# A change to a kernel

A Trainium2 kernel in Tile. Each change is traced through the code before it is run; then its result is given, and at the end why.

## The inputs

From the reference program:

~~~python
D_MODEL = 1024
BATCH = 1
SEQ = 1024
DEPTH = 1
CHUNK = 64
Q_BLOCK = 128
HEAD_DIM_A = 64
N_HEADS_A = D_MODEL // (2 * HEAD_DIM_A)
ATTN_WIDTH = N_HEADS_A * 2 * HEAD_DIM_A
ROPE_THETA = 10000.0
POOL_WINDOWS = (2, 4, 8, 16)
POOL_GROUPS = len(POOL_WINDOWS)
POOL_WIDTH = D_MODEL // 2
POOL_GROUP_DIM = POOL_WIDTH // POOL_GROUPS
N_BRANCHES = 2
IN_WIDTH = 3 * ATTN_WIDTH + POOL_WIDTH + N_BRANCHES * D_MODEL
SPLIT_POINTS = (ATTN_WIDTH, 2 * ATTN_WIDTH, 3 * ATTN_WIDTH, 3 * ATTN_WIDTH + POOL_WIDTH)
N_GROUPS = 4
EXPERTS_PER_GROUP = 8
N_EXPERTS = N_GROUPS * EXPERTS_PER_GROUP
TOP_K = 2
EXPERT_FF = D_MODEL // 2
MOE_BLOCK = 256
LN_EPS = 1e-5
RMS_EPS = 1e-5
ALPHA = (2.0 * DEPTH) ** 0.25
BETA = (8.0 * DEPTH) ** -0.25
NEG_INF = -1e30
kernel_name = 'hybrid_diffattn_pool_hmoe_deepnorm'
_first_inputs = setup_inputs
_narrow_inputs = setup_inputs
~~~

The reference program's inputs, by name, type and shape:

~~~text
x: float32 [1, 1024, 1024]
positions: int32 [1, 1024]
w_in: float32 [1, 1024, 5632]
gate_bias: float32 [1, 2048]
lam_vecs: float32 [1, 4, 64]
subln_gain: float32 [1, 128]
w_pool: float32 [1, 4, 128, 128]
pool_scale: float32 [1, 512]
w_branch_a: float32 [1, 1024, 1024]
w_branch_b: float32 [1, 512, 1024]
w_out: float32 [1, 1024, 1024]
ln1_gain: float32 [1, 1024]
ln1_bias: float32 [1, 1024]
w_router_group: float32 [1, 1024, 4]
b_router_group: float32 [1, 4]
w_router_expert: float32 [1, 1024, 32]
b_router_expert: float32 [1, 32]
w_gate_up: float32 [1, 32, 1024, 1024]
w_down: float32 [1, 32, 512, 1024]
ln2_gain: float32 [1, 1024]
ln2_bias: float32 [1, 1024]
~~~

## The kernel

This version passes the check below. Parts that the changes do not touch are left out, as marked.

~~~python
import math
from collections import deque
from contextlib import ExitStack
from functools import partial
import numpy as np
import concourse.bass as bass
import concourse.tile as tile
from concourse import mybir
F32 = mybir.dt.float32
F32R = mybir.dt.float32r
BF = mybir.dt.bfloat16
I32 = mybir.dt.int32
AF = mybir.ActivationFunctionType
OP = mybir.AluOpType
AX = mybir.AxisListType
IO = bass.IndirectOffsetOnAxis
DRAM = bass.MemoryType.DRAM
PSUM = bass.MemoryType.PSUM
T = 1024
D = 1024
NH = 8
NE = 32
CAP = 96
NBLK = -(-T // CAP)
ROWS = NBLK * CAP
MAXB = 2 * T // CAP
ALPHA = 2.0 ** 0.25
LAMBDA_INIT = 0.8 - 0.6 * math.exp(-0.3 * 0)
EPS = 1e-5
MAGIC = 1.5 * 2.0 ** 23
NEG = -1e30
BIG = 1e30
RS_BITS, RS_C, RS_K = float(0x5F1FFFF9), 2.38924456, 1 / 0.703952253
PE_N = 0.4167
LN2 = math.log(2.0)
W_BUFS = 5
NS = 15
NS2 = 9
NM = 3
M_AT = (13, 16, 17)
PRE = 5
MOE_ENG = ()
WH_BUFS = 5
XT_BUFS = 1
HT_BUFS = 1
Y_BUFS = 2
NXG = 4
COUNT_AT = 1
ROPE_POOL = (1,)
SQ_HI = 1
SQ_LO = 1
MEAN_LAG = 1
B = tuple(2300.0 + 550.0 * i for i in range(8))
FR = (0.5, 0.25, 0.25)
S5_LATE = ((32, "turn", 6),)
S5 = {
    1: (),
    2: ((13, "turn", 0), (15, "route", 0)),
    3: ((1, "turn", 1), (3, "route", 1), (8, "places", 0), (11, "turn", 2), (13, "place", 0), (13, "route", 2), (14, "places", 1)),
    4: ((2, "place", 1), (4, "places", 2), (10, "turn", 3), (10, "place", 2), (12, "route", 3)),
    5: ((3, "places", 3), (10, "turn", 4), (10, "place", 3), (12, "route", 4)),
    7: ((3, "places", 4), (10, "turn", 5), (10, "place", 4), (12, "route", 5), (21, "places", 5), (26, "place", 5)) + S5_LATE,
}
S5_END = (("logits", 6), ("route", 6), ("turn", 7), ("weights", 6), ("logits", 7), ("route", 7), ("places", 6), ("weights", 7), ("place", 6), ("places", 7), ("place", 7))
Y_OUT = (6, 7)
COMB = ()
M4 = 4
LN2_ORDER = tuple(range(8))
DVE_STATS = (0, 4)
LN2_LAST = 7
C_ID = 0
C_IOTA, C_FREQ, C_RCNT, C_P, C_DOWN, C_PAY, C_N = 128, 224, 225, 241, 242, 250, 314
P_GB, P_SUB, P_PS, P_N = 0, 16, 17, 21
def constants():
# ... lines 75 to 78 left out
    c[:, C_FREQ] = np.tile(freq, 4)
# ... lines 80 to 86 left out
def table():
    t = np.zeros((NE, NBLK, CAP, 4), np.float32)
    t[..., 0] = 4 * T
    t[..., 1] = T + np.arange(NE)[:, None, None] // 8 * CAP + np.arange(CAP)
    return t.reshape(NE * ROWS, 4)
def body(tc, ctx, A, out):
    nc = tc.nc
    PE, ACT, DVE, POOL, SP = nc.tensor, nc.scalar, nc.vector, nc.gpsimd, nc.sync
    cp = ctx.enter_context(tc.tile_pool(name="cp", bufs=1))
    S = ctx.enter_context(tc.tile_pool(name="S", bufs=NS))
    smp = tc.tile_pool(name="sm", bufs=1)
    sm = smp.__enter__()
    dr = ctx.enter_context(tc.tile_pool(name="dr", bufs=1, space=DRAM))
    uid = [0]
    ph3 = tc.tile_pool(name="ph3", reuse_waits="tile", bufs=1)
    ph = {"ph3": ph3.__enter__()}
    def nm(s):
        uid[0] += 1
        return f"{s}{uid[0]}"
    def slot(shape, dt, name):
        return S.tile([128] + shape, dt, name=nm(name), tag="S", bufs=NS)
    def slot2(shape, dt, name):
        return ph["S2"].tile([128] + shape, dt, name=nm(name), tag="S2", bufs=NS2)
    def raw4(shape, name="raw", dt=F32):
        return sm.tile([128] + shape, dt, name=nm(name), tag="raw4", bufs=2)
    def st(shape, name="st", dt=F32):
        return sm.tile([128] + shape, dt, name=nm(name), tag="st", bufs=8)
    def os_(shape, name="os", dt=F32):
        return ph["ph3"].tile([128] + shape, dt, name=nm(name), tag="os" if len(shape) < 2 else "os2", bufs=6 if len(shape) < 2 else 1)
    def tiny(shape, name, dt=F32, bufs=2):
        return (ph["S2"] if "S2" in ph else sm).tile([128] + shape, dt, name=nm(name), tag="t_" + name, bufs=bufs)
    def r(ap):
        return ap.bitcast(F32)
    def split(hi, lo, src):
        ACT.copy(hi, src)
        DVE.tensor_sub(lo, src, r(hi))
    def rsqrt_steps(y, x, q):
        return [
            lambda: (ACT.activation(y, x.bitcast(I32), AF.Exp, scale=-0.5 * LN2 / 2 ** 23, bias=rs_b),
                     ACT.activation(q, y, AF.Square)),
            lambda: (DVE.tensor_mul(x, x, q), DVE.scalar_tensor_tensor(q, x, -4.2, x, op0=OP.add, op1=OP.mult)),
            lambda: (DVE.scalar_tensor_tensor(q, q, 7.0, x, op0=OP.add, op1=OP.mult),
                     DVE.scalar_tensor_tensor(y, q, -7.0, y, op0=OP.add, op1=OP.mult)),
        ]
    def mm3(ps, a, b, start, stop):
        PE.matmul(ps, a[0], b[0], start=start, stop=False)
        PE.matmul(ps, a[0], b[1], start=False, stop=False)
        PE.matmul(ps, a[1], b[0], start=False, stop=stop)
    cst = cp.tile([128, C_N], F32, name="cst")
    par = cp.tile([128, P_N], F32, name="par")
    ident = cst[:, C_ID:C_ID + 128]
    eps = cp.tile([128, 1], F32, name="eps")
    DVE.memset(eps, EPS)
    rs_b = cp.tile([128, 1], F32, name="rs_b")
    DVE.memset(rs_b, 0.5 * LN2 * (127 - 0.0430))
    gain8 = cp.tile([128, 1], F32, name="gain8")
    neglam = cp.tile([128, 1], F32, name="neglam")
    RQ = [dr.tile([4, 32, 6, T], F32, name=f"RQ{p}") for p in range(4)]
    RK = [dr.tile([4, 32, 4, T], F32, name=f"RK{p}") for p in range(4)]
    RV = [dr.tile([2, T, 256], F32, name=f"RV{p}") for p in range(4)]
    OT = [dr.tile([128, 2, T], F32, name=f"OT{h}") for h in range(6)]
    Z = [dr.tile([128, T], F32, name=f"Z{m}") for m in range(8)]
    G0 = [dr.tile([128, T], F32, name=f"G0{m}") for m in range(8)]
    X1 = dr.tile([T, D], F32, name="X1")
    Y = dr.tile([T + 4 * CAP, D], F32, name="Y")
    TAB = dr.tile([NE * ROWS, 4], F32, name="TAB")
    order = A["order"]
    where = {k: i for i, k in enumerate(order)}
    n_half = 2 * where["wo", 0] + W_BUFS
    raws, halves = {}, {}
    state = {"conv": 0, "fill": 0.0}
    def w_load(i):
        if i < len(order) and i not in raws:
            raws[i] = raw4([1024], "wraw")
            SP.dma_start(raws[i], A["w1"][i])
    def w_ahead(n):
        while state["conv"] < min(n, n_half):
            j = state["conv"]
            w_load(j // 2)
            t = sm.tile([128, 2, 512], F32R, name=nm("w"), tag="w", bufs=W_BUFS)
            split(t[:, 0], t[:, 1], raws[j // 2][:, 512 * (j % 2):512 * (j % 2) + 512])
            halves[j] = t
            state["conv"] = j + 1
            if j % 2:
                w_load(j // 2 + 1)
                w_load(j // 2 + 2)
    def wt(key, j):
        i = 2 * where[key] + j
        w_ahead(i + 1)
        return halves[i].rearrange("p h (a b) -> p h a b", a=2 if key[0] == "v" else 4)
    def w_done(key, j):
        i = 2 * where[key] + j
        halves.pop(i)
        w_ahead(i + 1 + W_BUFS)
    xT = []
    ps1 = tc.tile_pool(name="ps1", reuse_waits="tile", bufs=8, space=PSUM)
    p1 = ps1.__enter__()
    pu = [[p1.tile([128, 512], F32, name=f"pu{m}{h}", tag="u", bufs=8) for h in range(2)] for m in range(4)]
    tabs = slot([2, T], F32, "tabs")
    tt = slot([2, T], F32, "tt")
    pf = slot([2, T], F32, "pf")
    for k in range(8):
        xr = raw4([T], "xr")
        SP.dma_start(xr, A["xT"][k])
        ur = st([512], "ur")
        SP.dma_start(ur, A["wu"][k])
        xt = slot([2, T], F32R, "xT")
        split(xt[:, 0], xt[:, 1], xr)
        xT.append(xt)
        uh, ul = st([512], "uh", F32R), st([512], "ul", F32R)
        split(uh, ul, ur)
        for m in range(4):
            for h in range(2):
                c, t = slice(m * 128, m * 128 + 128), slice(h * 512, h * 512 + 512)
                mm3(pu[m][h], (uh[:, c], ul[:, c]), (xt[:, 0, t], xt[:, 1, t]), k == 0, k == 7)
        if k == 1:
            lam_v = st([256], "lam_v")
            ACT.dma_start(cst, A["cst"])
            ACT.dma_start(par, A["par"])
            ACT.dma_start(lam_v, bass.AP(tensor=A["lam"].tensor, offset=0, ap=[[0, 128], [1, 256]]))
            ACT.dma_start(pf[:, 1].bitcast(I32), bass.AP(tensor=A["pos"].tensor, offset=0, ap=[[0, 128], [1, T]]))
            DVE.tensor_scalar(gain8, par[:, P_SUB:P_SUB + 1], (1.0 - LAMBDA_INIT) * -5.0 / 16, None, op0=OP.mult)
    w_ahead(W_BUFS)
    uT = [slot([2, T], F32, "uT") for _ in range(2)]
    for m in range(4):
        for h in range(2):
            ACT.copy(uT[m // 2][:, m % 2, h * 512:h * 512 + 512], pu[m][h])
    ps1.__exit__(None, None, None)
    DVE.tensor_copy(pf[:, 0], pf[:, 1].bitcast(I32))
    ang, n = pf[:, 0], pf[:, 1]
    DVE.tensor_scalar(ang, pf[:, 0], cst[:, C_FREQ:C_FREQ + 1], None, op0=OP.mult)
# ... lines 218 to 220 left out
    PI = 3.1415925
    for j, shift in ((1, 0.0), (0, 0.25)):
        rr = tt[:, j]
        DVE.tensor_scalar(n, ang, 1.0 / (2 * math.pi), shift, op0=OP.mult, op1=OP.add)
        DVE.tensor_scalar(n, n, MAGIC, MAGIC, op0=OP.add, op1=OP.subtract)
# ... lines 226 to 228 left out
        if shift:
            DVE.tensor_scalar(rr, rr, math.pi / 2, PI, op0=OP.add, op1=OP.min)
            DVE.tensor_scalar(rr, rr, -PI, None, op0=OP.max)
        else:
            DVE.tensor_scalar(rr, rr, PI, -PI, op0=OP.min, op1=OP.max)
        ACT.activation(tabs[:, j], rr, AF.Sin)
# ... lines 235 to 241 left out
    DVE.tensor_scalar(neglam, neglam, LAMBDA_INIT, None, op0=OP.subtract)
    cosT, sinT = tabs[:, 0], tabs[:, 1]
    cur = {"f": 0}
    def F(shape, name="f"):
        n = cur["f"] = cur["f"] + 1
        settle(("f", n - cur["nF"]))
        return cur["F"].tile([128] + shape, F32, name=nm(name), tag="F", bufs=cur["nF"])
    post = deque()
    def later(f, *tags):
        post.append((f, tags))
    soon = deque()
    def tick(n=1):
        while n > 0 and (post or soon):
            if soon:
                soon.popleft()()
            else:
                post.popleft()[0]()
            n -= 1
    def settle(tag=None):
        while any(tag is None or tag in x[1] for x in post):
            tick()
    def g_v(p):
        w = [wt(("v", p, j // 2), j % 2) for j in range(4)]
        for tp in range(4):
            ps = F([2, 256], "pv")
            for s in range(2):
                t = slice((2 * tp + s) * 128, (2 * tp + s) * 128 + 128)
                for k in range(8):
                    ww = w[k // 2]
                    mm3(ps[:, s], (xT[k][:, 0, t], xT[k][:, 1, t]), (ww[:, 0, k % 2], ww[:, 1, k % 2]), k == 0, k == 7)
                    if tp == 3 and s and k % 2:
                        w_done(("v", p, k // 4), k // 2 % 2)
                    if k % 4 == 3:
                        yield 12 * 256 * PE_N
            def done(ps=ps, tp=tp):
                hi, lo = st([2, 256], "vh", F32R), st([2, 256], "vl", F32R)
                split(hi, lo, ps)
                for j, x in enumerate((hi, lo)):
                    SP.dma_start(RV[p][j, tp * 256:tp * 256 + 256].rearrange("(s q) c -> q s c", s=2), r(x))
            later(done, ("f", cur["f"]), ("v", p))
    def rows(ps, key, h, act, last):
        t = slice(h * 512, h * 512 + 512)
        for k in range(8):
            w = wt(key, k // 4)
            mm3(ps, (w[:, 0, k % 4], w[:, 1, k % 4]), (act[k][:, 0, t], act[k][:, 1, t]), k == 0, k == 7)
            if last and k % 4 == 3:
                w_done(key, k // 4)
            if k % 2:
                yield 6 * 512 * PE_N
    def g_qk(p, which):
        R, q = (RQ[p], True) if which == "q" else (RK[p], False)
        for h in range(2):
            t = slice(h * 512, h * 512 + 512)
# ... lines 295 to 297 left out
            fa = ("f", cur["f"])
            yield from rows(pA, ("qk", p, which, 0), h, xT, h)
            def mulA(j, tab, pA=pA, o=o):
                o[j] = st([512], "o")
                DVE.tensor_mul(o[j], pA, tab)
# ... lines 303 to 307 left out
            def mulB(j, tab, pB=pB, o=o):
                x = st([512], "x")
                DVE.tensor_mul(x, pB, tab)
                e = POOL if j in ROPE_POOL and p else DVE
                (e.tensor_add if j else e.tensor_sub)(o[j], o[j], x)
            def out(j, o=o, t=t):
                hi, lo = st([512], "rh", F32R), st([512], "rl", F32R)
                if q:
                    ACT.activation(hi, o[j], AF.Copy, scale=0.125)
                    DVE.scalar_tensor_tensor(lo, o[j], 0.125, r(hi), op0=OP.mult, op1=OP.subtract)
                else:
                    split(hi, lo, o[j])
                for b, x in ((j, hi), (2 + j, lo)) + (((4 + j, hi),) if q else ()):
                    SP.dma_start(R[:, :, b, t].rearrange("j r t -> (j r) t"), r(x))
# ... lines 322 to 371 left out
            def done(ps=ps, t=t):
                o = st([512], "go")
                ACT.activation(o, ps, AF.Identity, bias=par[:, P_GB + m:P_GB + m + 1])
                SP.dma_start(G0[m][:, t], o)
# ... lines 376 to 389 left out
    def run(*gens):
        for g in gens:
            for _ in g:
                tick()
    def load_k(h, m):
        Kt[h, m] = ph["ph3"].tile([128, T], F32R, name=nm("K"), tag="K", bufs=3)
        POOL.dma_start(Kt[h, m], RK[h // 2][2 * (h % 2) + m].rearrange("r b t -> (r b) t"))
    def load_q(h, half):
        Qt[h, half] = slot([2, 2, 512], F32R, "Q")
        b = RQ[h // 2]
        for m in range(2):
            for o in range(2):
                POOL.dma_start(Qt[h, half][:, o, m], b[2 * (h % 2) + m, :, 2 * o:2 * o + 4, half * 512:half * 512 + 512])
    def load_v(h):
        Vt[h] = slot([2, 8, 128], F32R, "V")
        for j in range(2):
            POOL.dma_start(Vt[h][:, j], RV[h // 2][j].rearrange("(k q) c -> q k c", q=128)[:, :, (h % 2) * 128:(h % 2) * 128 + 128])
    Kt, Qt, Vt, oT = {}, {}, {}, {}
    pooled, mixed, sig = [], [], {}
    ps2 = tc.tile_pool(name="ps2", reuse_waits="tile", bufs=8, space=PSUM)
    cur.update(F=ps2.__enter__(), nF=8)
    gp = g_pool()
    for i, _ in enumerate(g_v(0)):
# ... lines 413 to 431 left out
    tri = cp.tile([128, 128], BF, name="tri")
    one = cp.tile([128, 128], BF, name="one")
    cum = cp.tile([128, NE], BF, name="cum")
    first = cp.tile([128, 2, NE], F32, name="first")[:CAP]
    spare = cp.tile([128, 4, 8], F32, name="spare")[:CAP]
    POOL.iota(spare, pattern=[[CAP, 4], [0, 8]], base=T + 1, channel_multiplier=1, allow_small_or_imprecise_dtypes=True)
    DVE.memset(first, 0.0)
    entry = cp.tile([128, 8, 2], I32, name="entry")
# ... lines 440 to 442 left out
    mean_w = cp.tile([128, 128], F32R, name="mean_w")
# ... lines 444 to 446 left out
    ps3 = tc.tile_pool(name="ps3", reuse_waits="tile", bufs=1, space=PSUM)
    p3 = ps3.__enter__()
    cur.update(F=p3, nF=2)
    fq = []
    def fill(ns):
        state["fill"] += ns
        while state["fill"] > 0 and fq:
            try:
                state["fill"] -= next(fq[0])
                tick()
            except StopIteration:
                fq.pop(0)
        if not fq:
            tick(2)
    done = set()
    def tracked(key, g):
        yield from g
        done.add(key)
    def need(key):
        while key not in done:
            fill(500.0)
        settle(key)
        state["fill"] = min(state["fill"], 0.0)
    Pt, stat = {}, {}
    def score(h, i, m):
        W = 128 * (i + 1)
        if m == 0:
            Pt[h, i] = [ph["ph3"].tile([128, T], F32, name=nm("P"), tag="P", bufs=5) for _ in range(2)]
# ... lines 475 to 478 left out
        ps = p3.tile([128, T], F32, name=nm("ps"), tag="S", bufs=2)
# ... lines 480 to 486 left out
    def weigh(h, i):
        W = 128 * (i + 1)
        p, st_ = Pt[h, i], stat[h, i]
        DVE.reciprocal(st_[:, 2:4], st_[:, 2:4])
        DVE.tensor_mul(st_[:, 3:4], st_[:, 3:4], neglam)
        ACT.activation(p[1][:, :W], p[1][:, :W], AF.Copy, scale=st_[:, 3:4])
        if i in COMB:
            ACT.activation(p[0][:, :W], p[0][:, :W], AF.Copy, scale=st_[:, 2:3])
    def combine(h, i):
        W = 128 * (i + 1)
        p, st_ = Pt[h, i], stat.pop((h, i))
        if i in COMB:
            POOL.tensor_add(p[0][:, :W], p[0][:, :W], p[1][:, :W])
            return
        DVE.scalar_tensor_tensor(p[0][:, :W], p[0][:, :W], st_[:, 2:3], p[1][:, :W], op0=OP.mult, op1=OP.add)
    aT = {}
    def transp(h, i, g):
# ... lines 504 to 512 left out
        ps = p3.tile([128, 4, 128], F32, name=nm("tp"), tag="T", bufs=1)
# ... lines 514 to 518 left out
    def av(h, pr):
        while soon:
            tick()
        o = p3.tile([128, 2, 256], F32, name=nm("po"), tag="O", bufs=1)
        n = 2 * pr + 2
        parts = [(0, 0, 0)] + [(n - 1, a, b) for a, b in ((0, 0), (0, 1), (1, 0))] + [(0, 0, 1), (0, 1, 0)]
# ... lines 525 to 531 left out
        def halves_():
            if SQ_HI == 0:
                POOL.tensor_copy(sq[:, 0], q)
            elif SQ_HI == 1:
                ACT.activation(sq[:, 0], o[:, 0], AF.Square)
            else:
                DVE.tensor_copy(sq[:, 0], q)
            (DVE if SQ_LO else POOL).tensor_sub(sq[:, 1], q, r(sq[:, 0]))
        def mean():
            for j in range(2):
                PE.matmul(o[:, 1], mean_w, sq[:, j], start=j == 0, stop=j == 1)
            ACT.activation(x, o[:, 1], AF.Identity, bias=eps)
        def done():
            of = os_([256], "of")
            DVE.scalar_tensor_tensor(of, o[:, 0], gain8, y, op0=OP.mult, op1=OP.mult)
            if h >= 6:
                if pr == 0:
                    oT[h] = slot([2, T], F32R, "oT")
                split(oT[h][:, 0, t], oT[h][:, 1, t], of)
            else:
                hl = [os_([256], "ohl", F32R) for _ in range(2)]
                split(hl[0], hl[1], of)
                for j in range(2):
                    SP.dma_start(OT[h][:, j, t], r(hl[j]))
# ... lines 556 to 607 left out
    s2 = tc.tile_pool(name="S2", reuse_waits="tile", bufs=1)
    ph["S2"] = s2.__enter__()
    mg = {}
    def load_gz(m):
        g, z = slot2([T], F32, "g"), slot2([T], F32, "gz")
        SP.dma_start(g, G0[m])
        SP.dma_start(z, Z[m])
        ACT.activation(g, g, AF.Sigmoid)
        return g, z
    def merged(m, q):
        b = 4 if q < 3 else 2
        if m % b == 0:
            mg[m // b, q] = (slot if q < 3 else slot2)([b, 2, 256], F32R, "mg")
        return mg[m // b, q][:, m % b]
# ... lines 622 to 625 left out
    for m in range(8):
        if m < 7:
            gz[m + 1] = load_gz(m + 1)
        if m == M4:
            ps3.__exit__(None, None, None)
            ps4 = tc.tile_pool(name="ps4", reuse_waits="tile", bufs=8, space=PSUM)
            cur.update(F=ps4.__enter__(), nF=8)
        for h in range(2):
            t = slice(h * 512, h * 512 + 512)
            if m % 3 == 0 or m >= M4:
                ps = F([512], "pa")
            else:
                if h == 0:
                    pa = p3.tile([128, T], F32, name=nm("pa"), tag="S", bufs=2)
                ps = pa[:, t]
            for _ in rows(ps, ("wa", m), h, oT, h):
                pass
            x = st([512], "mt")
            DVE.tensor_mul(x, ps, gz[m][0][:, t])
            DVE.tensor_add(x, x, gz[m][1][:, t])
            for q in range(2):
                d = merged(m, 2 * h + q)
                split(d[:, 0], d[:, 1], x[:, 256 * q:256 * q + 256])
    ps4.__exit__(None, None, None)
    w_ahead(n_half)
    wo = {}
    whole = {}
    for i in range(4, 8):
        whole[i] = slot([2, D], F32R, "wo")
        if i % 2 == 0:
            raw = slot([2, 1024], F32, "wraw")
        raws[where["wo", i]] = raw[:, i % 2]
        SP.dma_start(raw[:, i % 2], A["w1"][where["wo", i]])
    for i in range(8):
        b = where["wo", i]
        for h in range(2):
            k, n = i // 4 * 4 + i % 2 * 2 + h, i // 2 % 2
            c = slice(h * 512, h * 512 + 512)
            if i > 3:
                wo[k, n] = whole[i][:, 0, c], whole[i][:, 1, c]
                split(*wo[k, n], raws[b][:, c])
            elif 2 * b + h in halves:
                wo[k, n] = halves[2 * b + h][:, 0], halves[2 * b + h][:, 1]
            else:
                w_load(b)
                wo[k, n] = st([512], "wo", F32R), st([512], "wo", F32R)
                split(*wo[k, n], raws[b][:, c])
    lnp = [slot2([D], F32, "lnp") for _ in range(2)]
    for j in range(2):
        SP.dma_start(lnp[j], bass.AP(tensor=A["ln"].tensor, offset=j * D, ap=[[0, 128], [1, D]]))
    ps5 = tc.tile_pool(name="ps5", reuse_waits="tile", bufs=1, space=PSUM)
# ... lines 677 to 690 left out
    wr = ph["S2"].tile([128, 8, 36], F32, name="wr")
    br = ph["S2"].tile([128, 36], F32, name="br")
# ... lines 693 to 696 left out
    def turned(x):
        xT1 = raw4([8, 128], "xT1")
        for g in range(2):
            px = p5.tile([128, 4, 128], F32, name=nm("px"), tag="X", bufs=2)
            for k in range(4):
                PE.transpose(px[:, k], x[:, (4 * g + k) * 128:(4 * g + k) * 128 + 128], ident)
            ACT.copy(xT1[:, 4 * g:4 * g + 4], px)
        return xT1
    def logits(xT1):
        pr = p5.tile([128, 512], F32, name=nm("pr"), tag="R", bufs=2)
        for k in range(8):
            PE.matmul(pr[:, :36], xT1[:, k], wr[:, k], start=k == 0, stop=k == 7)
        lg = tiny([36], "lg")
        DVE.tensor_add(lg, pr[:, :36], br)
        return lg, pr
    def route(j, lg, pr):
# ... lines 713 to 717 left out
        ACT.activation(eg, lg[:, 0:4], AF.Exp, bias=ngm, accum_out=sg)
        le, to = lg[:, 4:36].rearrange("p (g e) -> p g e", g=4), lambda v: v[:, :, None].to_broadcast([128, 4, 8])
        mx, f, oh, t = tiny([2, 4], "mx"), tiny([2, 4], "f"), tiny([2, 4, 8], "oh"), tiny([2, 4, 8], "t", bufs=1)
        tg, fg = tiny([4], "tg"), tiny([1], "fg")
# ... lines 722 to 737 left out
        M = tiny([2, NE], "M")
# ... lines 739 to 743 left out
    def weights(j, s, mx, G, eg):
        gm, ngm, sg, me, gp, m1, m2, nm1, e2, w = (s[:, i:i + 1] for i in range(10))
        eq = tiny([2, 4], "eq", bufs=1)
        for k, m in enumerate((m1, m2)):
            DVE.scalar_tensor_tensor(eq[:, k], mx[:, k], 1.0, G, op0=OP.mult, op1=OP.mult, accum_out=m)
        DVE.tensor_reduce(me, eg, AX.X, OP.max)
# ... lines 750 to 753 left out
        DVE.tensor_scalar(w, e2, 1.0, None, op0=OP.add)
# ... lines 755 to 757 left out
    def places(j, M, Ms, pr):
        pp = pr[:, 256:288]
        PE.matmul(pp, tri, Ms, start=True, stop=False)
        PE.matmul(pp, one, cum, start=False, stop=True)
        oh = st([2, CAP + 2 * NE], "ohr")
        at = tiny([2], "at")
# ... lines 764 to 766 left out
        for k in range(2):
            t = tiny([NE], "pt", bufs=1)
            DVE.scalar_tensor_tensor(t, M[:, k], 1.0, pp, op0=OP.mult, op1=OP.mult, accum_out=at[:, k:k + 1])
        for k in range(2):
# ... lines 771 to 773 left out
    def place(j, M, pr, oh, at):
        pf = pr[:CAP, 384:448]
        for k in range(2):
            PE.matmul(pf, oh[:, k, :CAP], oh[:, k, CAP:], start=k == 0, stop=k == 1)
        DVE.tensor_add(first, first, pf.rearrange("p (c e) -> p c e", c=2))
        sf = tiny([2], "sf")
        for k in range(2):
            t = tiny([NE], "pt", bufs=1)
            DVE.scalar_tensor_tensor(t, M[:, k], float(ROWS), cst[:, C_IOTA:C_IOTA + NE], op0=OP.mult, op1=OP.mult,
                                     accum_out=sf[:, k:k + 1])
        DVE.tensor_add(entry[:, j], sf, at)
    def store_rows(j):
        for k in range(2):
            q = POOL.indirect_dma_start(out=TAB, out_offset=IO(ap=entry[:, j, k:k + 1], axis=0), in_=pay[:, j, k], in_offset=None,
                                        bounds_check=NE * ROWS - 1, oob_is_err=False)
            for o in scat:
                tc.declare_no_dep(q.ins, o.ins, reason="other rows of the table")
            scat.append(q)
    tl = [{} for _ in range(8)]
    def begin(j):
        xx = tl[j]["x"] = slot2([D], F32, "xx")
        POOL.dma_start(xx, A["x"][j * 128:j * 128 + 128])
        tl[j]["w"] = [p5.tile([128, 512], F32, name=nm("pw"), tag="W", bufs=4) for _ in range(2)]
        tl[j]["s"] = tiny([12], "bs")
    def mix(j, k, n):
        t = slice((j % 2) * 128, (j % 2) * 128 + 128)
        b = 4 if j < 6 else 2
        d = mg[k // b, j // 2][:, k % b]
        mm3(tl[j]["w"][n], (d[:, 0, t], d[:, 1, t]), wo[k, n], k == 0, k == 7)
    def residual(j, n):
        c, x = slice(n * 512, n * 512 + 512), tl[j]["x"]
        DVE.scalar_tensor_tensor(x[:, c], x[:, c], ALPHA, tl[j]["w"][n], op0=OP.mult, op1=OP.add)
        DVE.bn_stats(tl[j]["s"][:, 6 * n:6 * n + 6], x[:, c])
    def norm(j):
        x = tl[j]["x"]
        layer_norm(tiny, x, tl[j]["s"], x, *lnp)
        POOL.dma_start(X1[j * 128:j * 128 + 128], x)
    def step(what, j):
        if what == "turn":
            x = tl[j]["x"]
            tl[j]["t"] = turned(x)
            y = slot2([D], F32, "yy") if j in Y_OUT else x
            POOL.tensor_scalar(y, x, ALPHA, None, op0=OP.mult)
            POOL.dma_start(Y[j * 128:j * 128 + 128], y)
# ... lines 818 to 827 left out
        elif what == "places":
            tl[j]["p"] = places(j, *tl[j]["m"][:3])
        else:
            place(j, *tl[j]["p"])
            if j < 6:
                store_rows(j)
    with tc.manual_schedule(engines={mybir.EngineType.PE, mybir.EngineType.Activation}):
        for group in ((0, 1), (2,), (3,), (4,), (5,), (6, 7)):
            for j in group:
                begin(j)
            todo = list(S5[group[-1]])
            i = 0
            for n in range(2):
                for j in group:
                    for k in range(8):
                        while todo and todo[0][0] <= i:
                            step(*todo.pop(0)[1:])
                        mix(j, k, n)
                        i += 1
                    if i == 32:
                        for s_ in todo:
                            step(*s_[1:])
                    residual(j, n)
# ... lines 851 to 857 left out
    mo = ctx.enter_context(tc.tile_pool(name="mo", reuse_waits="tile", bufs=1))
    p6p = tc.tile_pool(name="ps6", reuse_waits="tile", bufs=1, space=PSUM)
    p6 = p6p.__enter__()
    def mt(shape, name, dt, bufs):
        return mo.tile([128] + shape, dt, name=nm(name), tag=name, bufs=bufs)
    def rt(shape, name, dt, bufs):
        return mt(shape, name, dt, bufs)[:CAP]
    def pt(shape, name, bufs, rows=128):
        return p6.tile([128] + shape, F32, name=nm(name), tag=name, bufs=bufs)[:rows]
    def extra(shape, name, dt=F32):
        return mo.tile([128] + shape, dt, name=nm(name), tag="M", bufs=NM)
    idx = rt([3, NE], "idx", I32, 1)
    tok, wgt = first[:, 0], first[:, 1]
    def rows_at(c, pad):
        no = rt([NE], "no", F32, 3)
        if isinstance(pad, bass.AP) and pad.shape[1] == NE:
            DVE.scalar_tensor_tensor(no, tok, 0.0, pad, op0=OP.is_equal, op1=OP.mult)
        else:
            DVE.tensor_scalar(no, tok, 0.0, pad, op0=OP.is_equal, op1=OP.mult)
        DVE.scalar_tensor_tensor(idx[:, c], tok, -1.0, no, op0=OP.add, op1=OP.add)
    rows_at(2, pay[:CAP, 0, 0, 3:4])
    xgs = [rt([D], f"xg{i}", F32, 1) for i in range(NXG)]
    def turn_to(n, name):
        return mt([2, n, CAP], name, F32R, {8: XT_BUFS, 4: HT_BUFS}[n])
    def transposed(src, n, name, t=None):
        t = t or turn_to(n, name)
        for g in range(0, n, 4):
            p = pt([4, CAP], "X", 3)
            for k in range(4):
                PE.transpose(p[:, k], src[:, (g + k) * 128:(g + k) * 128 + 128], ident[:CAP, :CAP])
            split(t[:, 0, g:g + 4], t[:, 1, g:g + 4], p)
        return t
    stream = [(e - (c > 3), c) for e in range(NE + 1) for c in range(6) if 0 <= e - (c > 3) < NE]
    expert = [8 * (i % 4) + i // 4 for i in range(NE)]
    pieces = {}
    def ahead(n):
        while len(pieces) < min(n, len(stream)):
            i = len(pieces)
            e, c = stream[i]
            w = slot([4, 512], F32, "we") if i % (NS + NM) not in M_AT else extra([4, 512], "we")
            q = SP.dma_start(w, A["we"][expert[e], c].rearrange("p (k n) -> p k n", k=4))
            tc.keep_in_program_order(q)
            pieces[e, c] = w
    split_ = {}
    def weights_(e, c, g):
        if (e, c, g) in split_:
            return split_[e, c, g]
        ahead(stream.index((e, c)) + 1)
        h = split_[e, c, g] = mt([2, 512], "wh", F32R, WH_BUFS)
        split(h[:, 0], h[:, 1], pieces[e, c][:, g])
        return h
    def product(ps, x, e, c, k0):
        for g in range(4):
            h, k = weights_(e, c, g), k0 + g
            mm3(ps, (x[:, 0, k], x[:, 1, k]), (h[:, 0], h[:, 1]), k == 0, k == (3 if c >= 4 else 7))
    ahead(13)
    ysc = []
    gat = []
    def gather(e):
        x = xgs[e % NXG]
        q = POOL.indirect_dma_start(out=x, out_offset=None, in_=X1, in_offset=IO(ap=idx[:, 2 * (e < NXG), expert[e]:expert[e] + 1], axis=0),
                                bounds_check=T - 1, oob_is_err=False)
        gat.append(q)
        return x
    def gu_half(e, x, c):
        ps = pt([512], "gu", 3, CAP)
        product(ps, x, e, c, 0)
        product(ps, x, e, c + 1, 4)
        return ps
    def hidden(h, g, u):
        ACT.activation(h, g, AF.Silu)
        DVE.tensor_mul(h, h, u)
        return h
    def down(e, hT):
        y = rt([D], "y", F32, Y_BUFS)
        for n in range(2):
            d = pt([512], "dn", 2, CAP)
            product(d, hT, e, 4 + n, 0)
            ACT.activation(y[:, n * 512:n * 512 + 512], d, AF.Copy, scale=wgt[:, expert[e]:expert[e] + 1])
        q = POOL.indirect_dma_start(out=Y, out_offset=IO(ap=idx[:, 1, expert[e]:expert[e] + 1], axis=0), in_=y, in_offset=None,
                                    bounds_check=T + 4 * CAP - 1, oob_is_err=True, compute_op=OP.add)
        for i, o in enumerate(ysc):
            if i % 4 != e % 4:
                tc.declare_no_dep(q.ins, o.ins, reason="another group's rows of Y")
        ysc.append(q)
    def count():
        pc = pt([2 + 2 * NE + 1], "X", 3)
        v, b = mt([3], "cv", F32, 1)[:NE], mt([2 * NE + 1], "cb", BF, 1)[:NE]
        nb, end = v[:, 0:1], v[:, 1:2]
        PE.matmul(pc[:NE, 0:1], cum, one[:, 0:1], start=True, stop=True)
        DVE.tensor_scalar(nb, pc[:NE, 0:1], 1.0 / CAP, -0.5 - 0.5 / CAP, op0=OP.mult, op1=OP.add)
        DVE.tensor_scalar(nb, nb, MAGIC, MAGIC, op0=OP.add, op1=OP.subtract)
        DVE.tensor_scalar(nb, nb, 0.0, None, op0=OP.max)
        DVE.tensor_copy(b[:, 2 * NE:], nb)
        PE.matmul(pc[:NE, 1:2], tri[:NE, :NE], b[:, 2 * NE:], start=True, stop=True)
        DVE.tensor_add(end, pc[:NE, 1:2], nb)
        DVE.tensor_scalar(b[:, :NE], cst[:NE, C_IOTA:C_IOTA + NE], end, None, op0=OP.is_ge)
        DVE.tensor_scalar(b[:, NE:2 * NE], b[:, :NE], nb, None, op0=OP.mult)
        po = pc[:1, 2:]
        PE.matmul(po, one[:NE, 0:1], b, start=True, stop=True)
        ov, ovi = mt([NE], "ov", F32, 1)[:1], mt([2 * NE + 1], "ovi", I32, 1)[:1]
        DVE.tensor_copy(ovi, po)
        DVE.tensor_sub(ov, cst[:1, C_IOTA:C_IOTA + NE], po[:, NE:2 * NE])
        DVE.tensor_scalar(ovi[:, NE:2 * NE], ov, 1.0, float(CAP), op0=OP.add, op1=OP.mult)
        return ovi
    def overflow(x, ovi):
        n_more = nc.values_load(ovi[0:1, 2 * NE:], min_val=0, max_val=MAXB)
        with tc.For_i(0, n_more, 1) as i:
            sp = [mybir.EngineType.SP]
            e = nc.values_load(ovi[0:1, bass.ds(i, 1)], engines=sp, min_val=0, max_val=NE - 1)
            s0 = nc.values_load(ovi[0:1, bass.ds(i + NE, 1)], engines=sp, min_val=0, max_val=ROWS - CAP)
            rows_ = rt([4], "rows", F32, 1)
            SP.dma_start(rows_, TAB.rearrange("(e s) c -> e s c", e=NE)[bass.ds(e, 1), bass.ds(s0, CAP)].rearrange("a s c -> s (a c)"))
            ri = rt([2], "ri", I32, 1)
            DVE.tensor_copy(ri, rows_[:, 0:2])
            POOL.indirect_dma_start(out=x, out_offset=None, in_=X1, in_offset=IO(ap=ri[:, 0:1], axis=0),
                                    bounds_check=T - 1, oob_is_err=False)
            def flat(src, n, name):
                t = extra([n, CAP], name)
                for g in range(0, n, 4):
                    p = pt([4, CAP], "X", 3)
                    for k in range(4):
                        PE.transpose(p[:, k], src[:, (g + k) * 128:(g + k) * 128 + 128], ident[:CAP, :CAP])
                    ACT.copy(t[:, g:g + 4], p)
                return t
            def whole(ps, x, c, k0, last):
                w = extra([4, 512], "we")
                SP.dma_start(w, A["we"][bass.ds(e, 1), c].rearrange("a p (k n) -> p (a k) n", k=4))
                for k in range(4):
                    PE.matmul(ps, x[:, k0 + k], w[:, k], start=k0 + k == 0, stop=k0 + k == last)
            xT1 = flat(x, 8, "xTo")
            g, u = pt([512], "gu", 3, CAP), pt([512], "gu", 3, CAP)
            for ps, c in ((g, 0), (u, 2)):
                whole(ps, xT1, c, 0, 7)
                whole(ps, xT1, c + 1, 4, 7)
            h = extra([512], "h")[:CAP]
            ACT.activation(h, g, AF.Silu)
            DVE.tensor_mul(h, h, u)
            hT1 = flat(h, 4, "hTo")
            y = rt([D], "y", F32, Y_BUFS)
            for n in range(2):
                d = pt([512], "dn", 2, CAP)
                whole(d, hT1, 4 + n, 0, 3)
                ACT.activation(y[:, n * 512:n * 512 + 512], d, AF.Copy, scale=rows_[:, 2:3])
            POOL.indirect_dma_start(out=Y, out_offset=IO(ap=ri[:, 1:2], axis=0), in_=y, in_offset=None,
                                    bounds_check=T + 4 * CAP - 1, oob_is_err=True, compute_op=OP.add)
    with tc.high_priority():
        gx = {e: gather(e) for e in range(NXG)}
    rows_at(1, spare.rearrange("p g e -> p (g e)"))
    rows_at(0, 4.0 * T)
    with tc.issue_after(gat[-1].ins):
        for j in (6, 7):
            store_rows(j)
    with ExitStack() as order_:
        if MOE_ENG:
            order_.enter_context(tc.manual_schedule(engines=set(getattr(mybir.EngineType, n) for n in MOE_ENG)))
        x, h = turn_to(8, "xT"), rt([512], "h", F32, 1)
        ahead(NS + NM)
        for g in range(PRE):
            weights_(0, g // 4, g % 4)
        transposed(gx.pop(0), 8, "xT", x)
        for e in range(NE):
            if e == COUNT_AT:
                ov = count()
            if e + NXG < NE:
                gx[e + NXG] = gather(e + NXG)
            g = gu_half(e, x, 0)
            hT = transposed(h, 4, "hT") if e else None
            u = gu_half(e, x, 2)
            hidden(h, g, u)
            if e + 1 < NE:
                x = transposed(gx.pop(e + 1), 8, "xT")
            if e:
                down(e - 1, hT)
    ln2 = slot([2, D], F32, "ln2")
    for j in range(2):
        SP.dma_start(ln2[:, j], bass.AP(tensor=A["ln"].tensor, offset=(2 + j) * D, ap=[[0, 128], [1, D]]))
    down(NE - 1, transposed(h, 4, "hT"))
    overflow(xgs[0], ov)
    zs = []
    for j in range(8):
        if j % 2 == 0:
            zp = slot([2, D], F32, "z")
        zs.append(zp[:, j % 2])
        SP.dma_start(zs[j], Y[j * 128:j * 128 + 128])
    ACT.activation(ln2[:, 0], ln2[:, 0], AF.Copy, scale=-5.0 / 16)
    warm = mt([1], "warm", F32, 1)
    ACT.activation(warm, eps, AF.Exp)
    os, vs = {}, {}
    def sums(j, i):
        if j not in DVE_STATS:
            v, o = vs[j], os[j // 2][:, j % 2]
            if i == 0:
                ACT.activation(o, zs[j], AF.Copy, scale=1.0 / D, accum_out=v[:, 0:1])
            else:
                ACT.activation(o, zs[j], AF.Square, bias=v[:, 0:1], scale=-1.0, accum_out=v[:, 4:5])
    def variance(j):
        z, v = zs[j], vs[j]
        var = v[:, 1:2]
        if j in DVE_STATS:
            b = mt([12], "bn", F32, 2)
            for h in range(2):
                DVE.bn_stats(b[:, 6 * h:6 * h + 6], z[:, 512 * h:512 * h + 512])
            DVE.bn_aggr(v[:, 0:2], b)
            DVE.tensor_scalar(var, var, EPS, None, op0=OP.add)
        else:
            DVE.tensor_scalar(var, v[:, 4:5], 1.0 / D, EPS, op0=OP.mult, op1=OP.add)
    def halves(j):
        n = 2 if j == LN2_LAST else 1
        return [slice(i * (D // n), (i + 1) * (D // n)) for i in range(n)]
    def first_root(j):
        v = vs[j]
        vs[j, "r"] = steps = rsqrt_steps(v[:, 2:3], v[:, 1:2], v[:, 3:4])
        steps[0]()
    def centred(j):
        DVE.scalar_tensor_tensor(zs[j], zs[j], vs[j][:, 0:1], ln2[:, 0], op0=OP.subtract, op1=OP.mult)
    def finish(j):
        o, y = os[j // 2][:, j % 2], vs[j][:, 2:3]
        for s in vs[j, "r"][1:]:
            s()
        for c in halves(j):
            DVE.scalar_tensor_tensor(o[:, c], zs[j][:, c], y, ln2[:, 1, c], op0=OP.mult, op1=OP.add)
            SP.dma_start(out[j * 128:j * 128 + 128, c], o[:, c])
    for j in range(8):
        if j % 2 == 0:
            os[j // 2] = slot([2, D], F32, "o")
        vs[j] = mt([5], "v", F32, 8)
    with tc.manual_schedule(engines={mybir.EngineType.Activation, mybir.EngineType.DVE}):
        j = LN2_ORDER + (None, None)
        variance(j[0])
# ... lines 1088 to 1101 left out
def arrange(x, positions, w_in, gate_bias, lam_vecs, subln_gain, w_pool, pool_scale, w_branch_a, w_branch_b, w_out,
            ln1_gain, ln1_bias, w_router_group, b_router_group, w_router_expert, b_router_expert, w_gate_up, w_down,
            ln2_gain, ln2_bias):
    a = lambda v: np.asarray(v)
    x, w_in = a(x)[0], a(w_in)[0]
    blocks, order = [], []
    def add(key, w):
        order.append(key)
        blocks.append(np.ascontiguousarray(w).reshape(128, 1024))
    def cols(w, c):
        return w[:, c].reshape(-1, 128, len(c)).transpose(1, 0, 2)
    r32 = np.arange(32)
    def qk(p, which):
        base = 0 if which == "q" else 1024
        for j in range(2):
            c = np.concatenate([base + (2 * p + m // 2) * 128 + (m % 2) * 64 + 32 * j + r32 for m in range(4)])
            add(("qk", p, which, j), cols(w_in, c))
    def v(p):
        w = cols(w_in, 2048 + p * 256 + np.arange(256))
        for j in range(2):
            add(("v", p, j), w[:, 4 * j:4 * j + 4])
    def gate(col, m):
        add(("g", col, m), cols(w_in, 3584 + col * 1024 + m * 128 + np.arange(128)))
# ... lines 1125 to 1140 left out
    for m in range(8):
        add(("wa", m), cols(wa, m * 128 + np.arange(128)))
    for k0 in (0, 4):
        for n in range(2):
            w = cols(wo, n * 512 + np.arange(512))
            for k in (k0, k0 + 2):
                add(("wo", k0 + 2 * n + k // 2 % 2), w[:, k:k + 2])
    par = np.zeros((128, P_N), np.float32)
    par[:, P_GB:P_GB + 16] = a(gate_bias)[0].reshape(16, 128).T
# ... lines 1150 to 1152 left out
    wr = np.concatenate([a(w_router_group)[0], a(w_router_expert)[0]], 1).reshape(8, 128, 36).transpose(1, 0, 2)
    gu, dn = a(w_gate_up)[0], a(w_down)[0]
    gu = gu.reshape(NE, 2, 4, 128, 2, 512).transpose(0, 4, 1, 3, 2, 5).reshape(NE, 4, 128, 2048)
    dn = dn.reshape(NE, 4, 128, 2, 512).transpose(0, 3, 2, 1, 4).reshape(NE, 2, 128, 2048)
    return dict(
        x=np.ascontiguousarray(x), xT=np.ascontiguousarray(x.T).reshape(8, 128, T), pos=a(positions).reshape(1, T),
        wu=np.ascontiguousarray(w_in[:, 3072:3584]).reshape(8, 128, 512), w1=np.stack(blocks), par=par,
        lam=a(lam_vecs).reshape(1, 256), cst=constants(), tab=table(), zero=np.zeros((4 * CAP, D), np.float32), wr=np.ascontiguousarray(wr), br=br,
        ln=np.stack([a(ln1_gain)[0], a(ln1_bias)[0], a(ln2_gain)[0], a(ln2_bias)[0]]),
        we=np.concatenate([gu, dn], 1),
    ), order
def kernel(**inputs):
    import concourse.bacc as bacc
    from concourse.bass_utils import run_bass_kernel_spmd
    nc = bacc.Bacc("TRN2", target_bir_lowering=False, num_devices=1)
    arrays, order = arrange(**inputs)
    A, feed = {"order": order}, {}
    for name, a in arrays.items():
        feed[f"in_{name}_dram"] = a
        A[name] = nc.dram_tensor(f"in_{name}_dram", a.shape, mybir.dt.from_np(a.dtype), kind="ExternalInput").ap()
    out = nc.dram_tensor("out_0_dram", (T, D), F32, kind="ExternalOutput").ap()
    with tile.TileContext(nc) as tc, ExitStack() as ctx:
        body(tc, ctx, A, out)
    res = run_bass_kernel_spmd(nc, [feed], core_ids=[0])
    return res.results[0]["out_0_dram"].reshape(1, T, D)
~~~

## The check

Each version is built for the chip and then run in the instruction-level simulator with its race detector on. The run must end, and the outputs must be finite and agree with the reference within bounds. A version can fail by a data race, a semaphore race, a deadlock, NaN or inf, wrong values, a read of memory that it has not written, or a refusal by the build. The simulator fills memory that was never written with NaN and refuses most reads of bytes that still belong to an earlier tile. Tile gives a tile its slot at its first write; tiles of one tag take their slots in the order in which the code first writes them, while other ready work may be reordered; a deadlock over slots is found when the kernel is built.

## Change 1, to the kernel above

~~~diff
--- before.py
+++ after.py
@@ -36,16 +36,13 @@
 W_BUFS = 5
 NS = 15
 NS2 = 9
-NM = 3
-M_AT = (13, 16, 17)
-PRE = 5
-MOE_ENG = ()
+NM = 1
+M_AT = (13,)
 WH_BUFS = 5
 XT_BUFS = 1
 HT_BUFS = 1
 Y_BUFS = 2
 NXG = 4
-COUNT_AT = 1
 ROPE_POOL = (1,)
 SQ_HI = 1
 SQ_LO = 1
@@ -879,14 +876,15 @@
     xgs = [rt([D], f"xg{i}", F32, 1) for i in range(NXG)]
     def turn_to(n, name):
         return mt([2, n, CAP], name, F32R, {8: XT_BUFS, 4: HT_BUFS}[n])
-    def transposed(src, n, name, t=None):
-        t = t or turn_to(n, name)
+    def transposes(src, n):
+        ps = []
         for g in range(0, n, 4):
-            p = pt([4, CAP], "X", 3)
+            ps.append(pt([4, CAP], "X", 3))
             for k in range(4):
-                PE.transpose(p[:, k], src[:, (g + k) * 128:(g + k) * 128 + 128], ident[:CAP, :CAP])
-            split(t[:, 0, g:g + 4], t[:, 1, g:g + 4], p)
-        return t
+                PE.transpose(ps[-1][:, k], src[:, (g + k) * 128:(g + k) * 128 + 128], ident[:CAP, :CAP])
+        return ps
+    def taken(t, g, p):
+        split(t[:, 0, 4 * g:4 * g + 4], t[:, 1, 4 * g:4 * g + 4], p)
     stream = [(e - (c > 3), c) for e in range(NE + 1) for c in range(6) if 0 <= e - (c > 3) < NE]
     expert = [8 * (i % 4) + i // 4 for i in range(NE)]
     pieces = {}
@@ -898,18 +896,29 @@
             q = SP.dma_start(w, A["we"][expert[e], c].rearrange("p (k n) -> p k n", k=4))
             tc.keep_in_program_order(q)
             pieces[e, c] = w
-    split_ = {}
-    def weights_(e, c, g):
-        if (e, c, g) in split_:
-            return split_[e, c, g]
-        ahead(stream.index((e, c)) + 1)
-        h = split_[e, c, g] = mt([2, 512], "wh", F32R, WH_BUFS)
-        split(h[:, 0], h[:, 1], pieces[e, c][:, g])
-        return h
-    def product(ps, x, e, c, k0):
-        for g in range(4):
-            h, k = weights_(e, c, g), k0 + g
-            mm3(ps, (x[:, 0, k], x[:, 1, k]), (h[:, 0], h[:, 1]), k == 0, k == (3 if c >= 4 else 7))
+    parts = [(e, c, g) for e, c in stream for g in range(2)]
+    ring = deque()
+    todo = {}
+    def split_next():
+        if state["split"] < len(parts):
+            e, c, g = parts[state["split"]]
+            state["split"] += 1
+            ahead(stream.index((e, c)) + 1)
+            h = mt([2, 2, 512], "wh", F32R, WH_BUFS)
+            split(h[:, 0], h[:, 1], pieces[e, c][:, 2 * g:2 * g + 2])
+            ring.append(h)
+    def put(n, f, *a):
+        todo.setdefault(state["used"] + n, []).append(partial(f, *a))
+    def product(ps, x, c, k0):
+        for g in range(2):
+            h = ring.popleft()
+            for i in range(2):
+                k = k0 + 2 * g + i
+                mm3(ps, (x[:, 0, k], x[:, 1, k]), (h[:, 0, i], h[:, 1, i]), k == 0, k == (3 if c >= 4 else 7))
+            state["used"] += 1
+            split_next()
+            for f in todo.pop(state["used"], ()):
+                f()
     ahead(13)
     ysc = []
     gat = []
@@ -919,47 +928,53 @@
                                 bounds_check=T - 1, oob_is_err=False)
         gat.append(q)
         return x
-    def gu_half(e, x, c):
+    def gu_half(x, c):
         ps = pt([512], "gu", 3, CAP)
-        product(ps, x, e, c, 0)
-        product(ps, x, e, c + 1, 4)
+        product(ps, x, c, 0)
+        product(ps, x, c + 1, 4)
         return ps
-    def hidden(h, g, u):
-        ACT.activation(h, g, AF.Silu)
-        DVE.tensor_mul(h, h, u)
-        return h
-    def down(e, hT):
-        y = rt([D], "y", F32, Y_BUFS)
-        for n in range(2):
-            d = pt([512], "dn", 2, CAP)
-            product(d, hT, e, 4 + n, 0)
-            ACT.activation(y[:, n * 512:n * 512 + 512], d, AF.Copy, scale=wgt[:, expert[e]:expert[e] + 1])
+    def scatter(e, y):
         q = POOL.indirect_dma_start(out=Y, out_offset=IO(ap=idx[:, 1, expert[e]:expert[e] + 1], axis=0), in_=y, in_offset=None,
                                     bounds_check=T + 4 * CAP - 1, oob_is_err=True, compute_op=OP.add)
         for i, o in enumerate(ysc):
             if i % 4 != e % 4:
                 tc.declare_no_dep(q.ins, o.ins, reason="another group's rows of Y")
         ysc.append(q)
+    def weighted(e, y, n, d):
+        ACT.activation(y[:, n * 512:n * 512 + 512], d, AF.Copy, scale=wgt[:, expert[e]:expert[e] + 1])
+        if n:
+            scatter(e, y)
+    def down(e, hT):
+        y = rt([D], "y", F32, Y_BUFS)
+        for n in range(2):
+            d = pt([512], "dn", 2, CAP)
+            product(d, hT, 4 + n, 0)
+            put(1, weighted, e, y, n, d)
     def count():
-        pc = pt([2 + 2 * NE + 1], "X", 3)
+        pc = pt([512], "gu", 3)[:, :2 + 2 * NE + 1]
+        ov, ovi = mt([NE], "ov", F32, 1)[:1], mt([2 * NE + 1], "ovi", I32, 1)[:1]
         v, b = mt([3], "cv", F32, 1)[:NE], mt([2 * NE + 1], "cb", BF, 1)[:NE]
         nb, end = v[:, 0:1], v[:, 1:2]
         PE.matmul(pc[:NE, 0:1], cum, one[:, 0:1], start=True, stop=True)
+        yield
         DVE.tensor_scalar(nb, pc[:NE, 0:1], 1.0 / CAP, -0.5 - 0.5 / CAP, op0=OP.mult, op1=OP.add)
         DVE.tensor_scalar(nb, nb, MAGIC, MAGIC, op0=OP.add, op1=OP.subtract)
         DVE.tensor_scalar(nb, nb, 0.0, None, op0=OP.max)
         DVE.tensor_copy(b[:, 2 * NE:], nb)
+        yield
         PE.matmul(pc[:NE, 1:2], tri[:NE, :NE], b[:, 2 * NE:], start=True, stop=True)
+        yield
         DVE.tensor_add(end, pc[:NE, 1:2], nb)
         DVE.tensor_scalar(b[:, :NE], cst[:NE, C_IOTA:C_IOTA + NE], end, None, op0=OP.is_ge)
         DVE.tensor_scalar(b[:, NE:2 * NE], b[:, :NE], nb, None, op0=OP.mult)
         po = pc[:1, 2:]
+        yield
         PE.matmul(po, one[:NE, 0:1], b, start=True, stop=True)
-        ov, ovi = mt([NE], "ov", F32, 1)[:1], mt([2 * NE + 1], "ovi", I32, 1)[:1]
+        yield
         DVE.tensor_copy(ovi, po)
         DVE.tensor_sub(ov, cst[:1, C_IOTA:C_IOTA + NE], po[:, NE:2 * NE])
         DVE.tensor_scalar(ovi[:, NE:2 * NE], ov, 1.0, float(CAP), op0=OP.add, op1=OP.mult)
-        return ovi
+        yield ovi
     def overflow(x, ovi):
         n_more = nc.values_load(ovi[0:1, 2 * NE:], min_val=0, max_val=MAXB)
         with tc.For_i(0, n_more, 1) as i:
@@ -973,7 +988,7 @@
             POOL.indirect_dma_start(out=x, out_offset=None, in_=X1, in_offset=IO(ap=ri[:, 0:1], axis=0),
                                     bounds_check=T - 1, oob_is_err=False)
             def flat(src, n, name):
-                t = extra([n, CAP], name)
+                t = slot([n, CAP], F32, name)
                 for g in range(0, n, 4):
                     p = pt([4, CAP], "X", 3)
                     for k in range(4):
@@ -981,7 +996,7 @@
                     ACT.copy(t[:, g:g + 4], p)
                 return t
             def whole(ps, x, c, k0, last):
-                w = extra([4, 512], "we")
+                w = slot([4, 512], F32, "we")
                 SP.dma_start(w, A["we"][bass.ds(e, 1), c].rearrange("a p (k n) -> p (a k) n", k=4))
                 for k in range(4):
                     PE.matmul(ps, x[:, k0 + k], w[:, k], start=k0 + k == 0, stop=k0 + k == last)
@@ -990,7 +1005,7 @@
             for ps, c in ((g, 0), (u, 2)):
                 whole(ps, xT1, c, 0, 7)
                 whole(ps, xT1, c + 1, 4, 7)
-            h = extra([512], "h")[:CAP]
+            h = slot([512], F32, "h")[:CAP]
             ACT.activation(h, g, AF.Silu)
             DVE.tensor_mul(h, h, u)
             hT1 = flat(h, 4, "hTo")
@@ -1008,31 +1023,47 @@
     with tc.issue_after(gat[-1].ins):
         for j in (6, 7):
             store_rows(j)
-    with ExitStack() as order_:
-        if MOE_ENG:
-            order_.enter_context(tc.manual_schedule(engines=set(getattr(mybir.EngineType, n) for n in MOE_ENG)))
+    state.update(split=0, used=0)
+    with tc.manual_schedule(engines={mybir.EngineType.PE, mybir.EngineType.Activation, mybir.EngineType.DVE}):
         x, h = turn_to(8, "xT"), rt([512], "h", F32, 1)
         ahead(NS + NM)
-        for g in range(PRE):
-            weights_(0, g // 4, g % 4)
-        transposed(gx.pop(0), 8, "xT", x)
+        for _ in range(WH_BUFS):
+            split_next()
+        for g, p in enumerate(transposes(gx.pop(0), 8)):
+            taken(x, g, p)
         for e in range(NE):
-            if e == COUNT_AT:
-                ov = count()
+            if e == 1:
+                counting, found = count(), []
+                for n in (1, 2, 5, 6, 9, 10):
+                    put(n, lambda: found.append(next(counting)))
             if e + NXG < NE:
                 gx[e + NXG] = gather(e + NXG)
-            g = gu_half(e, x, 0)
-            hT = transposed(h, 4, "hT") if e else None
-            u = gu_half(e, x, 2)
-            hidden(h, g, u)
+            g = gu_half(x, 0)
+            if e:
+                hT = turn_to(4, "hT")
+                put(1, taken, hT, 0, transposes(h, 4)[0])
+            put(2, ACT.activation, h, g, AF.Silu)
+            u = gu_half(x, 2)
             if e + 1 < NE:
-                x = transposed(gx.pop(e + 1), 8, "xT")
+                x = turn_to(8, "xT")
+                for i, p in enumerate(transposes(gx.pop(e + 1), 8)):
+                    if e:
+                        put(1 + i, taken, x, i, p)
+                    else:
+                        taken(x, i, p)
+            put(3 if 0 < e < NE - 1 else 1, DVE.tensor_mul, h, h, u)
             if e:
                 down(e - 1, hT)
+        hT = turn_to(4, "hT")
+        taken(hT, 0, transposes(h, 4)[0])
+        down(NE - 1, hT)
+        for n in sorted(todo):
+            for f in todo.pop(n):
+                f()
+    ov = found[-1]
     ln2 = slot([2, D], F32, "ln2")
     for j in range(2):
         SP.dma_start(ln2[:, j], bass.AP(tensor=A["ln"].tensor, offset=(2 + j) * D, ap=[[0, 128], [1, D]]))
-    down(NE - 1, transposed(h, 4, "hT"))
     overflow(xgs[0], ov)
     zs = []
     for j in range(8):
~~~

### Trace

1. Hunks in order.
   - Constants: `NM` 3→1, `M_AT` (13,16,17)→(13,); `PRE`, `MOE_ENG` and `COUNT_AT` are gone.
   - `transposed` becomes `transposes` (PE, tag "X") and `taken` (ACT/DVE split).
   - `weights_` becomes `parts`, `ring`, `todo`, `split_next` and `put`; "wh" tiles go from [2,512] to [2,2,512], still 5 buffers.
   - `gu_half`, `down`, `weighted` and `scatter` are rearranged; evacuations are deferred by `put`.
   - `count` becomes a generator; its PSUM tile moves from tag "X" to tag "gu".
   - `overflow`: tiles move from tag "M" to tag "S".
   - Main loop: manual order on PE, ACT and DVE; a final flush of `todo`; `ov = found[-1]`; the `ln2` load follows the last `down`.

2. Space. "wh": 2·2·512·4 = 8192 B, times 5 = 40960 (was 20480). "M": 8192 (was 24576). Net +4096 B, so bytes are needed.
   - S: 15·8192 = 122880.
   - Large `mo` tags: idx 384, no 384, xg 16384, M 8192, xT 6144, hT 3072, wh 40960, h 2048, y 8192 = 85760.
   - Together 208640. Against about 212,800 (the Trainium skill gives about 208 KiB usable), about 4,200 remain.
   - Small `mo`, each padded to 32 B: cv 32, cb 160, ov 128, ovi 288, rows 32, ri 32, warm 32, bn 128, v 256 = 1088.
   - `cp`: cst 1280, par 96, four scalars 128, tri 256, one 256, cum 64, first 256, spare 128, entry 64, mean_w 512 = 3040.
   - Sum 4128, leaving only some tens of bytes. The definition of `pay` is left out; `C_PAY` reserves 64 columns of `cst`, exactly 8·2·4, which fits a view of `cst`. A separate 256 B tile would overrun. The printed lines fit; this place stays thin.

3. PSUM space: X 3 + gu 3 + dn 2 = 8 banks, as before. `pt([512], "gu", 3)[:, :67]` is one bank.

4. Does the ring order match consumption? `stream` gives (0,0..3), then (1,0..3),(0,4),(0,5), …, finally (31,4),(31,5). The loop does g (c=0,1), u (2,3), `down(e-1)` (4,5), and after the loop `down(31)`. `parts` doubles each piece in g=0,1 and `product` pops two per piece. k = k0+2g+i covers 0..7 for gu and 0..3 for down, with start at k==0 and stop at 7 or 3. 192·2 = 384 parts and 384 pops; five splits precede the first pop. Order and accumulation flags match.

5. Can the ring lock? The sixth "wh" tile is written by `split_next()` after the first tile's matmuls are emitted. The split waits for earlier PE work and for its piece, and in the manual order it stands behind earlier ACT and DVE work.
   - `ahead(16)`: pieces 0–12, 14 and 15 fill 15 S slots, piece 13 takes M. Piece 16 waits for piece 0, whose two splits are emitted earlier; piece 29 (29%16=13) waits in M for piece 13. No wait points forward.

6. Callbacks at `used`, first trips.
   - e=0: g steps 1–4; Silu is put at 6; u steps 5–8; x(1) is taken at once; mul is put at 9.
   - e=1: the count stages are put at 9, 10, 13, 14, 17, 18. g runs 9–12; at 9, mul(h,u0) precedes the first count stage because it was put first. `transposes(h, 4)` follows step 12, so h is complete. hT is taken at 13, Silu writes h at 14, after the transposes that read the old h. u runs 13–16.
   - `down(0)` runs 17–20: x halves taken at 17 and 18, mul at 19, weighted n=0 at 19, weighted n=1 at 21, in the next g.
   
   hT is written at 13 and read from 17. x is complete at 18, before g at 21.

7. Middle trip e: the same offsets. h is multiplied at step 3 of `down(e-1)` and transposed after the next g. Old x is last read in u, then overwritten by `taken`; XT_BUFS=1 waits on PE reads already emitted. hT's old readers, `down(e-2)`, are likewise earlier.

8. Last trip e=31: no x callbacks; the `else 1` branch puts mul at step 1 of `down(30)`, so the following `transposes(h, 4)` reads finished data. weighted(30,1) fires at the first step of `down(31)`. weighted(31,0) fires at step 3, and weighted(31,1) remains for `for n in sorted(todo)`. Nothing is dropped.

9. "gu" slots with the extra count tile: g0, u0, g1, pc, u1, g2, u2. pc takes g0's slot, freed by Silu at 6; u1 takes u0's, freed by mul at 9, before its first write at 13; g2 (21) takes g1's, freed by Silu at 14; u2 (25) takes pc's, whose last read is at 18. No cycle in the fixed order.

10. Do `start=True` matmuls in pc destroy earlier columns? The Trainium skill states `first_mm` clears bits of the bank, not data. Column 0 is in any case read at stage 2, before the second matmul; each group is a single matmul. No other group uses that bank meanwhile.
    - Six `next` calls meet six yields; the sixth yields `ovi`, so `found[-1]` is the integer tile. `b` is fully written (2NE:, :NE, NE:2NE) before `po`.

11. "X" slots: per trip one h tile and two x tiles. Two x transposes precede their `taken`, which three slots hold; the next h tile reuses a slot taken earlier. "dn": d0 and d1 are read by `weighted` at step 3 and at the next g's first step, before the next `down`; for `down(30)` and `down(31)` the reads are those of step 8. Dependence tracking sees trace order, and callbacks are traced when called.

12. `scatter(e, y)` runs in increasing e, so index i in `ysc` remains the expert number; same-group orders stay. y is complete there: n=0 precedes n=1. `gather(e+NXG)` overwrites `xgs[e % 4]` after the transposes of expert e were emitted.

13. Names: `todo = {}` replaces the earlier list after its loop is over; `put` reads the new one. `partial` is imported. The lambda takes `counting` and `found`, each assigned once. `state` gets its two keys before the first `split_next`. Operands are legal: the DVE ops each have one PSUM input, ACT reads PSUM, POOL has none.

14. `overflow`: the loop takes 9 S tiles (xTo, 4 w, h, hTo, 2 w); `ln2` holds one more: 10 of 15. Expert pieces are all split before. `h` is written and read on 96 rows only; `flat` fills every column read. The z tiles come after the loop.

15. Weighing: data flow, slot order and callback order all close. The riskiest new access is the reuse of h by Silu at `put(2, ...)`, closed by `transposes(h, 4)` being traced first. What remains is a possible build refusal over SBUF space, with only some tens of bytes of room under an unprinted `pay`. The forecast is a pass.

Verdict before the run: it passes the check (chance of passing: 77 in 100).

### Result

The version passed the check. It also gave the right result on a Trainium2 chip.

## Why change 1 passed

A near version read memory that it had not written, or went out of bounds:

~~~text
RuntimeError: Attempt to read data for sbuf tensor xT1660_9750 (id: 1262) accessed memory that's potentially conflicting with
  - xT1638_9635 (line 859, 
~~~

From that version to this one:

~~~diff
--- before.py
+++ after.py
@@ -1048,5 +1048,8 @@
                 x = turn_to(8, "xT")
                 for i, p in enumerate(transposes(gx.pop(e + 1), 8)):
-                    put(1 + i, taken, x, i, p)
+                    if e:
+                        put(1 + i, taken, x, i, p)
+                    else:
+                        taken(x, i, p)
             put(3 if 0 < e < NE - 1 else 1, DVE.tensor_mul, h, h, u)
             if e:
~~~

The place most likely to break is expert 1's `x`. A callback queued with `put` runs only when a later `product` raises `state["used"]` to its count, or in the flush after the loop. At e=0 there is no `down`, because `if e:` skips it, and `used` stands at 8. In the near version `put(1 + i, taken, x, i, p)` therefore falls due at 9 and 10, inside expert 1's first gate product, whose `mm3(ps, (x[:, 0, k], ...)` for k=0,1 is traced before count 9. The matmuls read `x` before any `taken` has written it.

With `XT_BUFS = 1` those bytes still belong to expert 0's tile. The message names `xT1660` against `xT1638`. From one `turn_to(8, "xT")` to the next the code names h, 3 pieces, 5 "wh", 2 "X", gu, 4 "wh", gu, 4 "wh", then xT: 22 names, exactly the difference, so these are the tiles of experts 0 and 1.

In this version the `else` branch calls `taken(x, i, p)` at once for e=0. For e of 1 and above, `down(e - 1, hT)` supplies four counts, so both halves are written at its first two, before the next `gu_half`. The rule, a write traced before its read, comes from the code and the check's statement on the simulator; the message confirms it.

The trace in hindsight. The forecast was right. Step 6 decided it: "x(1) is taken at once", and expert 2's x is complete at 18, before its gate product at 21. Step 15 ranked the reuse of `h` as riskiest, but the near run shows the tighter spot was expert 1's `x`. Step 2 rested on left-out lines for `pay` and, unstated, for the closing of the earlier pools. The result settles its doubt: the build found room, and the callback, ring and slot orders of steps 4 to 12 held in the simulator and gave the right result on the chip.

To carry over. When writes are deferred to callbacks keyed on a work counter, check on the first and last trips, where some work is skipped, that each callback fires before the first reader of its tile is issued.
